# A change to a kernel

A Trainium2 kernel in raw Bass. Each change is traced through the code before it is run; then its result is given, and at the end why.

## The inputs

From the reference program:

~~~python
D_MODEL = 1024
BATCH = 1
SEQ = 256
DEPTH = 2
DEC_BATCH = 8
DEC_SEQ = 4
PAST_LEN = 2048
PAGE_SIZE = 128
HEAD_DIM = 64
MIX_WIDTH = D_MODEL
A_GROUPS = ((128, 1), (512, 4), (2048, 16))
A_HEADS_PER_GROUP = 2
A_HEADS = A_HEADS_PER_GROUP * len(A_GROUPS)
A_WIDTH = A_HEADS * HEAD_DIM
B_WIDTH = (MIX_WIDTH - A_WIDTH) // 2
C_WIDTH = MIX_WIDTH - A_WIDTH - B_WIDTH
C_HEADS = C_WIDTH // HEAD_DIM
CONV_WIDTH = 3
CHUNK = 128
BAND_BLOCK = 128
N_BUCKETS = 32
REL_MAX_DIST = 2048
PEER_HEADS = 8
N_KEYS = 128
N_EXPERTS = N_KEYS * N_KEYS
D_KEY = 256
TOPK_HALF = 16
TOPK = 16
PEER_BLOCK = 256
EPS = 1e-6
NEG = -1e30
SCALE = HEAD_DIM ** -0.5
IN_COLS = 3 * A_WIDTH + 3 * B_WIDTH + 2 * C_WIDTH
IN_SPLITS = (A_WIDTH, 2 * A_WIDTH, 3 * A_WIDTH, 3 * A_WIDTH + B_WIDTH, 3 * A_WIDTH + 2 * B_WIDTH,
             3 * A_WIDTH + 3 * B_WIDTH, 3 * A_WIDTH + 3 * B_WIDTH + C_WIDTH)
kernel_name = 'hymba_dilated_conv_gmlp_peer_step'
_drawn_inputs = setup_inputs
def setup_inputs(seed: int = 0) -> dict:
    key = jax.random.key(seed)
    ks = jax.random.split(key, 24)
    f32 = jnp.float32
    def nrm(k, shape, scale):
        return jax.random.normal(k, shape, f32) * scale
    return {
        'x_prompt': nrm(ks[0], (BATCH, SEQ, D_MODEL), 1.0),
        'x_sample': nrm(ks[1], (DEC_BATCH, DEC_SEQ, D_MODEL), 1.0),
        'cache_a_kv_w128': nrm(ks[2], (DEPTH, DEC_BATCH, min(A_GROUPS[0][0], PAST_LEN), 2, A_HEADS_PER_GROUP, HEAD_DIM), 1.0),
        'cache_a_kv_w512': nrm(ks[3], (DEPTH, DEC_BATCH, min(A_GROUPS[1][0], PAST_LEN), 2, A_HEADS_PER_GROUP, HEAD_DIM), 1.0),
        'cache_a_kv_w2048': nrm(ks[4], (DEPTH, DEC_BATCH, min(A_GROUPS[2][0], PAST_LEN), 2, A_HEADS_PER_GROUP, HEAD_DIM), 1.0),
        'state_b_conv': nrm(ks[5], (DEPTH, DEC_BATCH, CONV_WIDTH - 1, B_WIDTH), 1.0),
        'rel_bias': nrm(ks[6], (N_BUCKETS, A_HEADS), 0.5),
        'norm_mix': 1.0 + nrm(ks[7], (DEPTH, D_MODEL), 0.05),
        'w_in': nrm(ks[8], (DEPTH, D_MODEL, IN_COLS), D_MODEL ** -0.5),
        'q_norm': 1.0 + nrm(ks[9], (DEPTH, HEAD_DIM), 0.05),
        'k_norm': 1.0 + nrm(ks[10], (DEPTH, HEAD_DIM), 0.05),
        'conv_w': nrm(ks[11], (DEPTH, CONV_WIDTH, B_WIDTH), CONV_WIDTH ** -0.5),
        'c_v_norm': 1.0 + nrm(ks[12], (DEPTH, C_HEADS, HEAD_DIM), 0.05),
        'c_ws': nrm(ks[13], (DEPTH, C_HEADS, CHUNK, CHUNK), CHUNK ** -0.5),
        'c_bs': 1.0 + nrm(ks[14], (DEPTH, C_HEADS, CHUNK), 0.1),
        'w_out': nrm(ks[15], (DEPTH, MIX_WIDTH, D_MODEL), MIX_WIDTH ** -0.5),
        'norm_ffn': 1.0 + nrm(ks[16], (DEPTH, D_MODEL), 0.05),
        'peer_wq': nrm(ks[17], (DEPTH, D_MODEL, PEER_HEADS * D_KEY), D_MODEL ** -0.5),
        'peer_k1': nrm(ks[18], (DEPTH, N_KEYS, D_KEY // 2), (D_KEY // 2) ** -0.5),
        'peer_k2': nrm(ks[19], (DEPTH, N_KEYS, D_KEY // 2), (D_KEY // 2) ** -0.5),
        'peer_u': nrm(ks[20], (DEPTH, N_EXPERTS, D_MODEL), D_MODEL ** -0.5),
        'peer_v': nrm(ks[21], (DEPTH, N_EXPERTS, D_MODEL), 0.25),
    }
def setup_inputs(seed=0):
    import zlib
    import numpy as np
    out = dict(_drawn_inputs(seed))
    spreads = {}
    factors = {'q_norm': 5.394}
    for name, (base, spread) in spreads.items():
        noise = np.random.default_rng([zlib.crc32(name.encode()), seed]).standard_normal(out[name].shape)
        drawn = base * np.exp(spread * noise) if base else spread * noise
        out[name] = __import__('jax').numpy.asarray(drawn.astype(out[name].dtype))
    for name, factor in factors.items():
        out[name] = (out[name] * factor).astype(out[name].dtype)
    return out
~~~

## The kernel

This version passes the check below. Parts that the changes do not touch are left out, as marked.

~~~python
from contextlib import ExitStack
import numpy as np
import concourse.bass as bass
from concourse import mybir
F32 = mybir.dt.float32
U32 = mybir.dt.uint32
ACT = mybir.ActivationFunctionType
ALU = mybir.AluOpType
AX = mybir.AxisListType
P = 128
D = 1024
DEPTH = 2
SEQ = 256
NB, NT = 8, 4
NS = NB * NT
TOKENS = SEQ + NS
# ... lines 17 to 19 left out
HD = 64
GROUPS = ((128, 1), (512, 4), (2048, 16))
NG = len(GROUPS)
HEADS = 2 * NG
AW = HEADS * HD
BW = (D - AW) // 2
CW = D - AW - BW
CH = CW // HD
IN_COLS = 3 * AW + 3 * BW + 2 * CW
KCH = D // P
TOK_W = 352
TOK = AW + CW
W_SLOT = KCH * TOK_W
# ... lines 33 to 38 stand in the diff
          ("A", ("AS",)), ("B", ("BS",)), (3, ("xb0", "gc0")), (4, ("xb1", "gc1")), (5, ("T1", "T2")),
          (6, ("u1", "u2")), (7, ("gb0", "gb1")))
N_IN, N_OUT, N_Q = len(CHUNKS), 4, 8
N_W = N_IN + N_OUT + 2
CHUNK_OF = {name: c for c, (_, names) in enumerate(CHUNKS) for name in names}
IN_DONE = [OUTS.index(names[-1]) + 1 for _, names in CHUNKS]
N_BUCKETS = 32
REL_MAX = 2048
NEG = -1e30
EPS = 1e-6
SCALE = HD ** -0.5
# ... lines 50 to 53 left out
PICKS = PH * TOP
GROUP = 2
COLS = 2 * PICKS + PICKS // 4
GROUPS_A_LAYER = COLS // GROUP
TILE_END = (2 * PICKS // 2 // GROUP, 2 * PICKS // GROUP, COLS // GROUP)
PARTS = ((0, 0, 1), (0, 1, 1), (0, 2, 2), (0, 4, 2), (0, 6, 2), (1, 0, 2), (1, 2, 2), (1, 4, 2), (1, 6, 2), (2, 0, 2))
# ... lines 60 to 62 left out
TOP_AFTER = (None, None, 3, 12, 21, 31, 43, 55, 71, 83)
MERGE_AFTER = (None, 0, 5, 14, 23, 34, 46, 58, 74, 86)
PICK_AFTER = (None, 1, 7, 17, 26, 38, 50, 62, 78, 90)
GATE_AFTER = (None, 3, 9, 19, 29, 41, 53, 65, 81, 93)
COPY_AFTER = (None, None, None, 11, 19, 21, 22, 30, 42, 54)
COPY_LAG = 2
QUERY_AT = {1: (4, 0), 3: (4, 1), 5: (5, 0), 7: (5, 1), 9: (6, 0), 11: (6, 1), 13: (7, 0), 15: (7, 1)}
XN_GROUP = 58
PITCH = 384
LOW = -3.0e38
SLOTS = 13
# ... lines 74 to 80 stand in the diff
    for n in range(COLS):
        while True:
            j = SLOT_ORDER[at % SLOTS]
            at += 1
            if n < NOT_BEFORE.get(j, 0):
                continue
            if FIRST_WRING <= j < FIRST_QF and n >= COLS - BEFORE_W:
                continue
            break
        slot.append(j)
        before.append(last[j])
        count[j] += 1
        use.append(count[j])
        last[j] = n
    return slot, before, use, count, max(last[FIRST_WRING:FIRST_QF])
SLOT_OF, BEFORE, USE, USES, LAST_WRING = slot_table()
def bucket(dist):
    d = np.maximum(np.asarray(dist), 0)
    half = N_BUCKETS // 2
    ratio = np.log(np.maximum(d, 1).astype(np.float32) / half) / np.log(REL_MAX / half)
    large = np.minimum(half + (ratio * (N_BUCKETS - half)).astype(np.int32), N_BUCKETS - 1)
    return np.where(d < half, d, large).astype(np.int32)
def shape_constants():
# ... lines 104 to 111 left out
    half = NS // 2
# ... lines 113 to 129 left out
    for n in range(NS):
        for h in range(2):
            row = NS * (n // half) + half * h + n % half
# ... lines 133 to 149 left out
def trunk(nc, io):
    ctx = ExitStack()
    with ctx:
        def sb(name, shape, dt=F32):
            return ctx.enter_context(nc.sbuf_tensor(name, shape, dt))
        def sem(name):
            return ctx.enter_context(nc.semaphore(name))
        xr = sb("xr", [P, KCH, TOKENS])
        xn = sb("xn", [P, TILES, D])
        xt = sb("xt", [P, KCH, TOKENS])
# ... lines 160 to 231 left out
        zt = take(3 * (SEQ + 2)).rearrange("p (c n) -> p c n", c=3)
# ... lines 233 to 257 left out
        cother = flat_qf[0:2 * NS, 3800:3800 + P + NS]
        relw = cand[0:N_BUCKETS + 1, 0:HEADS * P].rearrange("p (h n) -> p h n", h=HEADS)
        relt = scores[0:N_BUCKETS + 1, 0:HEADS * NT * 2 * NS].rearrange("p (h n) -> p h n", h=HEADS)
        bank = [ctx.enter_context(nc.psum_tensor(f"bank{i}", [P, 512], F32)) for i in range(8)]
        lg_ps = {1: (((0, 2), bank[4][:, 0:512]), ((1, 3), bank[5][:, 0:512]), ((4,), bank[6][:, 0:256]), ((5,), bank[7][:, 0:256])),
                 0: (((0, 2, 4), bank[3][:, 0:384]), ((1, 3, 5), bank[4][:, 0:384]))}
        slog = bank[7][0:2 * NS, 0:NG * (P + NS)].rearrange("p (g n) -> p g n", g=NG)
        prob_banks = {1: (bank[5], bank[6], bank[7]), 0: (bank[3], bank[4])}
        ya_bank = {1: bank[6], 0: bank[5]}
        pts_ps = bank[3][:, 0:NG * 2 * NS].rearrange("p (g n) -> p g n", g=NG)
# ... lines 268 to 274 stand in the diff
        x_loaded, const_loaded, set_done, small_loaded = sem("x_loaded"), sem("const_loaded"), sem("set_done"), sem("small_loaded")
        mask_loaded, mix_ready = sem("mask_loaded"), sem("mix_ready")
        rel_ready, bias_ps, bias_wide, bias_sample = sem("rel_ready"), sem("bias_ps"), sem("bias_wide"), sem("bias_sample")
        skew_written, toep_loaded = sem("skew_written"), sem("toep_loaded")
        w_loaded = [sem("w_loaded0"), sem("w_loaded1")]
        sq_done, ms_ps, root_done, xt_done = sem("sq_done"), sem("ms_ps"), sem("root_done"), sem("xt_done")
        x_done, xs_ps, xs_done = sem("x_done"), sem("xs_ps"), sem("xs_done")
        in_ps, took_a, took_d = sem("in_ps"), sem("took_a"), sem("took_d")
        cv_sq, cv_mean, cv_root, vc_done = sem("cv_sq"), sem("cv_mean"), sem("cv_root"), sem("vc_done")
        qms_ps, qk_root, qk_done = sem("qms_ps"), sem("qk_root"), sem("qk_done")
# ... lines 285 to 297 left out
            sem("score_ps"), sem("score_done"), sem("pick_done"), sem("gexp_done"), sem("idx_done"), sem("gate_done"))
        row_in = [sem(f"row_in{j}") for j in range(SLOTS)]
        dot_done, diag_done, v_used = sem("dot_done"), sem("diag_done"), sem("v_used")
        N_ROWS = 2 + NG * NT + 2 + 1
        ident = ident2[:, 0, :]
        def tile_of(group):
            return 0 if group < TILE_END[0] else 1 if group < TILE_END[1] else 2
        def region(p):
            _, h0, heads = PARTS[p]
            return 2 * NK * h0, 2 * NK * (h0 + heads)
# ... lines 308 to 318 stand in the diff
            return len(BY_DVE) * l + BY_DVE.index(name) + 1
        block = ctx.enter_context(nc.Block())
        @block.sync
        def _(sp):
            sp.dma_start(means[:, :, :], io["c_means"].rearrange("p (a n) -> p a n", a=2)).then_inc(x_loaded, 16)
            sp.dma_start(xr[:, :, :], io["x_cols"]).then_inc(x_loaded, 16)
            sp.dma_start(gains[:, :, :], io["gain_cols"]).then_inc(x_loaded, 16)
            def load_w(l, c):
                if c < N_IN:
                    which = CHUNKS[c][0]
# ... lines 329 to 339 left out
            def shift(l, m):
                b, part = m // 3, m % 3
                for (win, _), src, dst, rows in zip(GROUPS, ("cache_a_kv_w128", "cache_a_kv_w512", "cache_a_kv_w2048"),
# ... lines 343 to 360 left out
            for l in range(DEPTH):
# ... lines 362 to 365 left out
                for c in range(2, N_IN + 2):
                    sp.wait_ge(in_ps, len(OUTS) * l + IN_DONE[c - 2])
# ... lines 368 to 390 left out
        def _(pool):
# ... lines 392 to 394 left out
            for l in range(DEPTH):
                for b in range(NB):
                    r = slice(b * NT, b * NT + NT)
# ... lines 398 to 407 left out
            for l in range(0, DEPTH):
                if l:
                    pool.wait_ge(v_used, COLS * l)
                else:
                    pool.wait_ge(bias_sample, 1)
# ... lines 413 to 434 left out
                pool.dma_start(io["k_cols"][l], kt[:, :, 0:SEQ]).then_inc(rows_out, 16)
# ... lines 436 to 440 left out
                for g, (win, _) in enumerate(GROUPS):
# ... lines 442 to 464 left out
        def _(a):
# ... lines 466 to 474 left out
            def bias_copy():
                for h in range(HEADS):
                    a.wait_ge(bias_ps, h + 1)
                    a.activation(wide[:, h, :], bank[bias_bank[h]][:, 0:PITCH], ACT.Copy).then_inc(bias_wide, 1)
            def norm_square(l, i):
                a.activation(xt[:, :, cols_of(i)], xr[:, :, cols_of(i)], ACT.Square).then_inc(sq_done, 1)
            def norm_root(l, i):
                a.wait_ge(ms_ps, 3 * l + i + 1)
                a.activation(rs[:, cols_of(i)], ms_bank(i)[:, 0:ROWS[i]], ACT.Sqrt, bias=eps[:, 0:1]).then_inc(root_done, 1)
            def y_copy(l, i):
                b0 = 4 + 2 * (i % 2)
                a.wait_ge(v_used, COLS * l + GROUP * TILE_END[i])
                for half in range(2):
                    last = a.activation(xn[0:ROWS[i], i, 512 * half:512 * half + 512], bank[b0 + half][0:ROWS[i], :], ACT.Copy)
                last.then_inc(x_done, 1)
            def xs_copy(l, i):
                r = ROWS[i]
                if i < 2:
                    for half in range(2):
                        a.wait_ge(xs_ps, 6 * (l - 1) + 2 * i + half + 1)
                        last = a.activation(xr[:, 4 * half:4 * half + 4, cols_of(i)], bank[2 * i + half][:, :].rearrange("p (c n) -> p c n", c=4), ACT.Copy)
                else:
                    a.wait_ge(xs_ps, 6 * l)
                    last = a.activation(xr[:, :, cols_of(i)], bank[6][:, 0:KCH * NS].rearrange("p (c n) -> p c n", c=KCH), ACT.Copy)
                a.drain()
                norm_square(l, i)
            def tok_out(l, name):
                i = 2 if name[1] == "S" else int(name[1])
                r, b = ROWS[i], out_bank(name)
                vals = kvn[:, 1, :] if i == 2 else tok[:, i, 0:AW]
                a.wait_ge(in_ps, len(OUTS) * l + OUTS.index(name) + 1)
                if name[0] == "A":
                    a.activation(vals[0:r, 0:TOK_W], b[0:r, 0:TOK_W], ACT.Copy).then_inc(took_a, 1)
                else:
                    a.activation(vals[0:r, TOK_W:AW], b[0:r, 0:AW - TOK_W], ACT.Copy)
                    a.activation(tok[0:r, i, AW:TOK], b[0:r, AW - TOK_W:TOK_W], ACT.Gelu_apprx_tanh).then_inc(took_a, 1)
# ... lines 511 to 519 left out
            def qk_out(l, j):
                name = ("q0", "q1", "q2", "k0", "k1", "k2")[j]
                b = out_bank(name)
                a.wait_ge(in_ps, len(OUTS) * l + OUTS.index(name) + 1)
                a.activation(raw[:, j, :], b[:, 0:TOKENS], ACT.Copy)
                a.activation(sqb[:, j, :], b[:, 0:TOKENS], ACT.Square).then_inc(took_a, 1)
            def qk_sqrt(l, j):
                a.wait_ge(qms_ps, 6 * l + j + 1)
                a.activation(sqb[:, j, :], bank[ms_of[j]][:, 0:TOKENS], ACT.Sqrt, bias=eps[:, 0:1]).then_inc(qk_root, 1)
            def col_out(l, name, dst, func=ACT.Copy):
                w = dst.shape[0]
                a.wait_ge(in_ps, len(OUTS) * l + OUTS.index(name) + 1)
                a.activation(dst, out_bank(name)[0:w, 0:TOKENS], func).then_inc(took_a, 1)
# ... lines 533 to 543 left out
            def sample_prob_copy(l):
# ... lines 545 to 547 left out
                for h in range(2):
                    near = pz[:, 0:8 * 36].rearrange("p (a b w) -> p a b w", a=2, b=4)[:, :, :, 16 * h:16 * h + NT]
                    a.activation(near, src[:, 0, :, h, :].rearrange("p a (b t) -> p a b t", t=NT), ACT.Copy)
                    far = pz[:, 8 * 36:2400].rearrange("p (g a m w) -> p g a m w", g=2, a=2, m=16)[:, :, :, :, 16 * h]
                    a.activation(far, src[:, 1:3, :, h, :], ACT.Copy)
                a.activation(ptn[0:NS, :, :], ptn_ps, ACT.Copy).then_inc(probt_done, 1)
            def sample_value_copy(l):
                a.wait_ge(pv_done, l + 1)
                a.activation(pvs[0:2 * NS, :, :], pv_ps, ACT.Copy).then_inc(pv_copied, 1)
            def sample_value_out(l):
                a.wait_ge(pvt_done, l + 1)
                src = pvt_ps.rearrange("p g (a h m) -> p g a h m", a=2, h=2)
                for h in range(2):
                    r = slice(64 * h, 64 * h + 64)
                    last = a.activation(yt[r, 0:3, SEQ:TOKENS].rearrange("p g (a m) -> p g a m", a=2), src[r, :, :, h, :], ACT.Copy)
                last.then_inc(yas_done, 1)
            def prob_copy(l, slot, q):
                a.wait_ge(probt_ps, 3 * l + slot + 1)
                blocks = HEADS * (q + 1)
                for j, b in enumerate(prob_banks[q]):
                    k = min(4, blocks - 4 * j)
                    last = a.activation((pt0 if q == 0 else pt1)[:, 4 * j:4 * j + k, :],
                                        b[:, 0:k * P].rearrange("p (s n) -> p s n", s=k), ACT.Copy)
                last.then_inc(probt_done, 1)
            def ya_copy(l, slot, q):
                a.wait_ge(ya_ps, 2 * l + slot + 1)
                a.activation(yt[:, 0:3, q * P:q * P + P],
                             ya_bank[q][:, 0:384].rearrange("p (g n) -> p g n", g=NG), ACT.Copy).then_inc(ya_done, 1)
            def h_square(l, j):
                a.wait_ge(h_done, 8 * l + j + 1)
                a.activation(xt[:, j, :], xr[:, j, :], ACT.Square).then_inc(hsq_done, 1)
            def xn_copy(l, i):
                b0 = (4, 6, 2)[i]
                a.wait_ge(xn_ps, 3 * l + i + 1)
                for half in range(2):
                    last = a.activation(xn[:, i, 512 * half:512 * half + 512], bank[b0 + half][:, :], ACT.Copy)
                last.then_inc(xn_done, 1)
            def qf_copy(l, chunk, j):
                a.wait_ge(qf_ps, 16 * l + 2 * chunk + j + 1)
                a.activation(qf[:, 2 * chunk + j, :], bank[2 * (chunk % 2) + j][:, 0:TOKENS], ACT.Copy).then_inc(qf_done, 1)
            def weigh(l, b):
                c0, c1 = GROUP * b, GROUP * b + GROUP
# ... lines 590 to 596 left out
                for n in range(c0, c1):
                    a.activation(weight[:, n:n + 1], act[:, n:n + 1], ACT.Copy, scale=gate[:, n:n + 1])
# ... lines 599 to 601 left out
                for n in range(c0, c1):
                    a.activation(diag[:, n % 16, 0:w], mask, ACT.Copy, scale=weight[:, n:n + 1]).then_inc(diag_done, 1)
            def score_copy(l, p):
                a.wait_ge(score_ps, NP * l + p + 1)
                if p >= 5:
                    a.wait_ge(idx_done, NP * l + p - 3)
                c0, c1 = region(p)
                a.activation(scores[:, c0:c1], bank[score_bank[p]][:, 0:c1 - c0], ACT.Copy).then_inc(score_done, 1)
            def gate_exp(l, p):
                a.wait_ge(pick_done, NP * l + p + 1)
                _, h0, heads = PARTS[p]
                a.activation(ts[:, h0:h0 + heads, :], ts[:, h0:h0 + heads, :], ACT.Exp).then_inc(gexp_done, 1)
            for l in range(0, DEPTH):
                if l == 0:
                    for i in range(TILES):
                        norm_square(l, i)
                    for i in range(TILES):
                        norm_root(l, i)
                    tok_out(l, "A0")
                    tok_out(l, "A1")
                    bias_copy()
                else:
                    y_copy(l - 1, 2)
                    a.drain()
                    tok_out(l, "A0")
                    xs_copy(l, 2)
                    tok_out(l, "A1")
                    norm_root(l, 2)
                tok_out(l, "B0")
                tok_out(l, "B1")
                cv_squares(l, (0, 1))
                cv_sqrt(l, 1, (0, 1))
                qk_out(l, 0)
                qk_out(l, 1)
                qk_out(l, 2)
                qk_sqrt(l, 0)
                qk_sqrt(l, 1)
                qk_out(l, 3)
                qk_sqrt(l, 2)
                qk_out(l, 4)
                qk_out(l, 5)
                qk_sqrt(l, 3)
                qk_sqrt(l, 4)
                tok_out(l, "AS")
                qk_sqrt(l, 5)
                tok_out(l, "BS")
# ... lines 648 to 650 left out
                a.activation(kvn[:, 0, :], bank[6][0:NS, 0:AW], ACT.Copy).then_inc(row_copied, 1)
                sample_exps(l)
                col_out(l, "xb0", xbt[:, 0, :])
                sample_prob_copy(l)
                exps(l, 1, 2 * P, lgp[:, 1])
                col_out(l, "xb1", xbt[:, 1, :])
                a.wait_ge(in_ps, len(OUTS) * l + OUTS.index("T1") + 1)
                a.activation(xbt[0:64, 2, :], out_bank("T1")[0:64, 0:TOKENS], ACT.Copy)
                a.activation(gu[64:128, 0, :], out_bank("T1")[64:128, 0:TOKENS], ACT.Gelu_apprx_tanh).then_inc(took_a, 1)
                exps(l, 2, P, lgp[:, 0])
                prob_copy(l, 1, 1)
                a.wait_ge(in_ps, len(OUTS) * l + OUTS.index("T2") + 1)
                a.activation(gt[0:64, 2, :], out_bank("T2")[64:128, 0:TOKENS], ACT.Copy).then_inc(took_a, 1)
                col_out(l, "u1", gu[:, 1, :], ACT.Gelu_apprx_tanh)
                ya_copy(l, 0, 1)
                col_out(l, "u2", gu[:, 2, :], ACT.Gelu_apprx_tanh)
                prob_copy(l, 2, 0)
                sample_value_copy(l)
                col_out(l, "gb0", gt[:, 0, :])
                sample_value_out(l)
                ya_copy(l, 1, 0)
                col_out(l, "gb1", gt[:, 1, :])
# ... lines 673 to 675 left out
                a.activation(rs[:, :], bank[3][:, 0:TOKENS], ACT.Sqrt, bias=eps[:, 0:1]).then_inc(hroot_done, 1)
# ... lines 677 to 689 left out
                for b in range(GROUPS_A_LAYER):
                    weigh(l, b)
                    if b - COPY_LAG in QUERY_AT:
                        chunk, j = QUERY_AT[b - COPY_LAG]
                        qf_copy(l, chunk, j)
                    for p in range(3, NP):
                        if b == COPY_AFTER[p]:
                            score_copy(l, p)
                    for p in range(1, NP):
                        if b == PICK_AFTER[p]:
                            gate_exp(l, p)
                    if b == XN_GROUP + 1:
# ... lines 702 to 712 stand in the diff
        def _(v):
            v.memset(relb[N_BUCKETS:N_BUCKETS + 1, :], 1.0)
            v.memset(eps[:, :], EPS)
            v.memset(layer0[:, :], 0.0)
            v.memset(wss[:, :, :, :], 0.0)
            v.drain().then_inc(set_done, 1)
            def bias_rows():
                v.wait_ge(const_loaded, 16 * 7)
                v.tensor_copy(relw, relb[:, :].unsqueeze(2).broadcast_to([N_BUCKETS + 1, HEADS, P]))
                for g in range(NG):
# ... lines 723 to 726 left out
            def bias_add():
                v.wait_ge(bias_ps, HEADS + 1)
                last = v.tensor_tensor(sbias[:, :, :], bank[6][0:2 * NS, 0:NG * (P + NS)].rearrange("p (g n) -> p g n", g=NG),
                                       cother.unsqueeze(1).broadcast_to([2 * NS, NG, P + NS]), ALU.add)
                last.then_inc(bias_sample, 1)
            def norm_apply(l, i):
                c = cols_of(i)
# ... lines 734 to 736 left out
                for k in range(KCH):
                    last = v.scalar_tensor_tensor(out=xt[:, k, c], in0=xr[:, k, c], scalar=gains[:, l, k:k + 1], in1=rs[:, c],
                                                  op0=ALU.mult, op1=ALU.mult)
                last.then_inc(xt_done, 1)
# ... lines 741 to 768 left out
            def query_windows(l):
                v.drain()
                v.wait_ge(qz_clear, l + 1)
                for h in range(2):
                    r = slice(64 * h, 64 * h + 64)
                    near = qz[r, 0:8 * 36].rearrange("p (a b w) -> p a b w", a=2, b=4)[:, :, :, 16 * h:16 * h + NT]
                    v.tensor_copy(near, qt[r, 0, SEQ:TOKENS].rearrange("p (a b t) -> p a b t", a=2, b=4))
                    far = qz[r, 8 * 36:2400].rearrange("p (g a m w) -> p g a m w", g=2, a=2, m=16)[:, :, :, :, 16 * h]
                    v.tensor_copy(far, qt[r, 1:3, SEQ:TOKENS].rearrange("p g (a m) -> p g a m", a=2))
                    all_ = qblk[r].rearrange("p g (a h m) -> p g a h m", a=2, h=2)[:, :, :, h, :]
                    last = v.tensor_copy(all_, qt[r, :, SEQ:TOKENS].rearrange("p g (a m) -> p g a m", a=2))
# ... lines 780 to 792 left out
            def read_logits(l, q):
                n = P * (q + 1)
                for heads, b in lg_ps[q]:
                    k = len(heads)
                    hs = slice(heads[0], heads[-1] + 1, 2)
# ... lines 798 to 824 left out
            def conv_in(l, ch, name):
                w = P if ch < 2 else 64
                b = out_bank(name)
                v.wait_ge(in_ps, len(OUTS) * l + OUTS.index(name) + 1)
                v.wait_ge(took_a, by_act(l, ("xb0", "xb1", "T1")[ch]))
                v.tensor_tensor(zt[0:w, ch, 2:2 + SEQ], b[0:w, 0:SEQ], xbt[0:w, ch, 0:SEQ], ALU.mult)
                v.tensor_tensor(zs[0:w, ch, :, 2:6], b[0:w, SEQ:TOKENS].rearrange("p (b t) -> p b t", b=NB),
                                xbt[0:w, ch, SEQ:TOKENS].rearrange("p (b t) -> p b t", b=NB), ALU.mult).then_inc(took_d, 1)
            def conv_taps(l):
                v.drain()
                for j in range(3):
                    for ch in range(3):
                        w = 128 if ch < 2 else 64
                        tap = cwt[0:w, l, ch, j:j + 1]
                        for src, dst in ((zt[0:w, ch, j:j + SEQ], acc[0:w, ch, 0:SEQ]),
                                         (zs[0:w, ch, :, j:j + NT], acc[0:w, ch, SEQ:TOKENS].rearrange("p (b t) -> p b t", b=NB))):
# ... lines 841 to 845 left out
            def conv_keep(l):
                for c, w in ((slice(0, 2), P), (slice(2, 3), 64)):
                    v.tensor_copy(crt[0:w, c, 0:2], zt[0:w, c, SEQ:SEQ + 2])
# ... lines 849 to 851 left out
            def mixed(l, i):
                b = out_bank("mx0" if i == 0 else "mx1")
                at_, r, c = 3 * P if i == 2 else 0, ROWS[i], cols_of(i)
# ... lines 855 to 857 left out
                if i != 1:
                    last.then_inc(took_d, 1)
            def part_views(p):
                c0, c1 = region(p)
                _, h0, heads = PARTS[p]
                h1 = h0 + heads
                return scores[:, c0:c1], cand[:, c0:c1], slice(2 * h0, 2 * h1), slice(h0, h1), slice(TOP * h0, TOP * h1), heads
            def route_top(l, p):
                sc, ca, js, _, _, heads = part_views(p)
# ... lines 867 to 880 left out
            def route_merge(l, p):
                sc, ca, js, hs, _, heads = part_views(p)
# ... lines 883 to 937 left out
            def route_gate(l, p):
                _, _, _, hs, _, heads = part_views(p)
# ... lines 940 to 947 left out
            def dots(l, b):
                i = tile_of(b)
                for n in range(GROUP * b, GROUP * b + GROUP):
# ... lines 951 to 955 left out
            for l in range(0, DEPTH):
# ... lines 957 to 986 left out
                conv_in(l, 0, "gc0")
                softmax_share(l, 1, 2 * P, lgp[:, 1])
                conv_in(l, 1, "gc1")
# ... lines 990 to 992 left out
                conv_in(l, 2, "T2")
# ... lines 994 to 996 left out
                v.wait_ge(in_ps, len(OUTS) * l + OUTS.index("mx1") + 1)
                v.wait_ge(took_a, by_act(l, "u2"))
                for i in range(TILES):
                    mixed(l, i)
                v.wait_ge(took_a, by_act(l, "gb1"))
                v.tensor_tensor(yt[:, 3:5, :], acc[:, 0:2, :], gt[:, 0:2, :], ALU.mult)
                v.tensor_tensor(yt[0:64, 5, :], acc[0:64, 2, :], gt[0:64, 2, :], ALU.mult).then_inc(yb_done, 1)
                for j in range(KCH):
                    v.wait_ge(h_ps, 8 * l + j + 1)
                    v.tensor_tensor(xr[:, j, :], bank[j % 3][:, 0:TOKENS], xr[:, j, :], ALU.add).then_inc(h_done, 1)
# ... lines 1007 to 1009 left out
                for k in range(KCH):
                    v.scalar_tensor_tensor(out=xt[:, k, :], in0=xr[:, k, :], scalar=gains[:, l, KCH + k:KCH + k + 1], in1=rs[:, :],
# ... lines 1012 to 1018 left out
                for b in range(GROUPS_A_LAYER):
                    if b == TILE_END[0]:
                        v.wait_ge(xn_done, 3 * l + 3)
                    dots(l, b)
                    for p in range(1, NP):
                        if b == TOP_AFTER[p]:
                            route_top(l, p)
                        if b == MERGE_AFTER[p]:
                            route_merge(l, p)
                        if b == PICK_AFTER[p]:
                            route_pick(l, p)
# ... lines 1030 to 1036 stand in the diff
        def _(pe):
            def bias_prompt():
                pe.wait_ge(rel_ready, 1)
                for h in range(HEADS):
                    if h == HEADS - 1:
                        pe.wait_ge(bias_wide, 1)
                    pe.matmul(bank[bias_bank[h]][:, 0:PITCH], relw[:, h, :], cprompt[:, h // 2, :], start=True, stop=True).then_inc(bias_ps, 1)
            def bias_samples():
                pe.wait_ge(bias_wide, HEADS)
                for g in range(NG):
                    for j in range(2 * NT):
                        last = pe.matmul(bank[6][0:2 * NS, g * (P + NS):(g + 1) * (P + NS)], relt[:, 2 * g + j // NT, j % NT * 2 * NS:(j % NT + 1) * 2 * NS],
                                         csample[:, g, j % NT, :], start=(j == 0), stop=(j == 2 * NT - 1))
                last.then_inc(bias_ps, 1)
            def norm_mean(l, i):
                pe.wait_ge(sq_done, 3 * l + i + 1)
                for k in range(KCH):
                    last = pe.matmul(ms_bank(i)[:, 0:ROWS[i]], means[:, 0, :], xt[:, k, cols_of(i)], start=(k == 0), stop=(k == KCH - 1))
                last.then_inc(ms_ps, 1)
            def turn_x(l, i):
                r = ROWS[i]
                pe.wait_ge(x_done, 3 * (l - 1) + i + 1)
                for half in range(2):
                    for c in range(4):
                        k = 4 * half + c
                        o = bank[2 * i + half][:, c * P:(c + 1) * P] if i < 2 else bank[6][:, k * NS:(k + 1) * NS]
# ... lines 1063 to 1091 stand in the diff
                    pe.wait_ge(qk_root, 6 * l + j - 2)
                pe.matmul(bank[ms_of[j]][:, 0:TOKENS], means[:, 1, :], sqb[:, j, :], start=True, stop=True).then_inc(qms_ps, 1)
            def sample_rows(l):
                pe.wait_ge(qk_done, 6 * (l + 1))
                for g in range(NG):
                    last = pe.transpose(bank[6][0:NS, g * P:(g + 1) * P], kt[:, g, SEQ:TOKENS], ident)
                last.then_inc(row_ps, 1)
            def windows_of(buf, b):
                a, b4 = b // 4, b % 4
                near = near_windows(buf)[:, a, NS * b4:NS * b4 + NS]
                far = [[far_windows(buf)[:, g, a, NS * (NT * b4 + t):NS * (NT * b4 + t) + NS] for t in range(NT)] for g in range(2)]
                return slice(NS * a, NS * a + NS), near, far
            def sample_keys(l, b):
                if b == 0:
                    pe.wait_ge(qz_done, l + 1)
# ... lines 1107 to 1113 left out
            def new_logits(l):
                for g in range(NG):
                    last = pe.matmul(slog[:, g, P:P + NS], qblk[:, g, :], kt[:, g, SEQ:TOKENS], start=False, stop=(g == NG - 1))
# ... lines 1117 to 1142 left out
            def logits(l, q):
# ... lines 1144 to 1150 left out
                for heads, b in lg_ps[q]:
                    for j, h in enumerate(heads):
                        r = slice(64 * (h % 2), 64 * (h % 2) + 64)
# ... lines 1154 to 1162 left out
            def values(l, slot, q):
                pe.wait_ge(probt_done, 3 * l + slot + 1)
                for h in range(HEADS):
                    r = slice(64 * (h % 2), 64 * (h % 2) + 64)
# ... lines 1167 to 1171 left out
            def mix(l, i):
                name = "mx0" if i == 0 else "mx1"
                if i < 2:
                    bank_free(l, name)
                at_, r = 3 * P if i == 2 else 0, ROWS[i]
                for c in range(3):
# ... lines 1178 to 1181 left out
                    for h in range(h0, h1):
                        rows = slice(64 * ((h + 1) % 2), 64 * ((h + 1) % 2) + 64)
                        wt = wmt[:, l, h, :] if i < 2 else wss[:, l, h, :]
                        last = pe.matmul(o[rows, :], tok[0:r, i, AW + h * HD:AW + h * HD + HD], wt, start=False, stop=True)
                if i != 1:
                    last.then_inc(in_ps, 1)
            def score(l, p):
                o = bank[score_bank[p]]
                i, h0, heads = PARTS[p]
                if i == 2:
                    for q in range(4):
                        for j in range(4):
                            last = pe.matmul(o[NS * q:NS * q + NS, j * P:(j + 1) * P], qf[:, 4 * q + j, SEQ:TOKENS], ktt[:, l, j % 2, :],
                                             start=True, stop=True)
                else:
                    for j in range(2 * heads):
                        last = pe.matmul(o[:, j * P:(j + 1) * P], qf[:, 2 * h0 + j, cols_of(i)], ktt[:, l, j % 2, :],
                                         start=True, stop=True)
                last.then_inc(score_ps, 1)
            def queries(l, chunk, j, ks=range(KCH)):
# ... lines 1202 to 1208 left out
                for k in ks:
                    if chunk == 0 and j == 0:
                        pe.wait_ge(ht_done, 8 * l + k + 1)
                    last = pe.matmul(bank[2 * (chunk % 2) + j][:, 0:TOKENS], w[:, k, j * P:j * P + P], xt[:, k, :],
# ... lines 1213 to 1215 left out
            def token_rows(l, i):
                b0 = (4, 6, 2)[i]
                for k in range(KCH):
                    o = bank[b0 + k // 4][:, k % 4 * P:(k % 4 + 1) * P]
                    if i < 2:
                        last = pe.transpose(o, xt[:, k, cols_of(i)], ident)
                    else:
                        for q in range(4):
                            last = pe.matmul(o[NS * q:NS * q + NS, :], xt[:, k, cols_of(i)], ident, start=True, stop=True)
                last.then_inc(xn_ps, 1)
            def open_y(l, i):
# ... lines 1227 to 1229 left out
                for k in range(KCH):
                    pe.matmul(bank[b0 + k // 4][0:ROWS[i], k % 4 * P:(k % 4 + 1) * P], xr[:, k, cols_of(i)], ident, start=(k % 4 == 0), stop=False)
            def add_rows(l, n, i, last_one):
                b0, r = 4 + 2 * (i % 2), ROWS[i]
                pe.wait_ge(diag_done, COLS * l + n + 1)
                for half in range(2):
                    last = pe.matmul(bank[b0 + half][0:r, :], diag[:, n % 16, 0:r], ring[SLOT_OF[n]][:, D + 512 * half:D + 512 * half + 512],
                                     start=False, stop=last_one)
                last.then_inc(v_used, 1)
            for l in range(0, DEPTH):
                if l == 0:
# ... lines 1241 to 1267 stand in the diff
                qk_mean(l, 3)
                qk_mean(l, 4)
                for b in range(0, 3):
                    sample_keys(l, b)
                out(l, "AS")
                qk_mean(l, 5)
                for b in range(3, 5):
                    sample_keys(l, b)
                out(l, "BS")
                for b in range(5, NB):
# ... lines 1278 to 1280 left out
                out(l, "xb0")
                out(l, "gc0")
                turn_sample_probs(l)
                logits(l, 1)
                out(l, "xb1")
                out(l, "gc1")
                logits(l, 0)
                out(l, "T1")
                turn_probs(l, 1, 1)
                out(l, "T2")
                out(l, "u1")
# ... lines 1292 to 1295 left out
                out(l, "u2")
# ... lines 1297 to 1306 left out
                out(l, "gb0")
                values(l, 2, 0)
                out(l, "gb1")
                pe.wait_ge(ya_done, 2 * l + 2)
                pe.wait_ge(yb_done, l + 1)
                pe.wait_ge(took_d, by_dve(l, "mx1"))
                pe.wait_ge(yas_done, l + 1)
                for j in range(KCH):
# ... lines 1315 to 1319 left out
                    for k in range(KCH):
                        last = pe.matmul(bank[j % 3][:, 0:TOKENS], w[:, k, (j % 2) * P:(j % 2 + 1) * P], yt[:, k, :], start=(k == 0), stop=(k == KCH - 1))
                    last.then_inc(h_ps, 1)
                    if j >= 2:
                        pe.wait_ge(hsq_done, 8 * l + j - 1)
                        pe.matmul(bank[3][:, 0:TOKENS], means[:, 0, :], xt[:, j - 2, :], start=(j == 2), stop=False)
                for k in (KCH - 2, KCH - 1):
                    pe.wait_ge(hsq_done, 8 * l + k + 1)
                    last = pe.matmul(bank[3][:, 0:TOKENS], means[:, 0, :], xt[:, k, :], start=False, stop=(k == KCH - 1))
# ... lines 1329 to 1347 left out
                for n in range(COLS):
                    i = tile_of(n // GROUP)
                    end = (n + 1) % GROUP == 0 and (n + 1) // GROUP in TILE_END
                    add_rows(l, n, i, end)
                    b = n // GROUP
                    if n % GROUP and b in QUERY_AT:
                        queries(l, *QUERY_AT[b], range(KCH // 2, KCH))
                    elif n % GROUP and b + 1 in QUERY_AT:
                        queries(l, *QUERY_AT[b + 1], range(0, KCH // 2))
                    if n == GROUP * 11 - 1:
# ... lines 1358 to 1360 left out
                    if n == GROUP * 19 - 1:
# ... lines 1362 to 1366 left out
                    if n == GROUP * 20 - 1:
                        pe.wait_ge(score_done, NP * l + 4)
                        score(l, NP - 1)
                    if n == GROUP * XN_GROUP:
                        pe.wait_ge(score_done, NP * (l + 1))
                        token_rows(l, 1)
                        token_rows(l, 2)
                    if end:
                        if i == 0:
                            pe.wait_ge(xn_done, 3 * l + 3)
                        if i < 2:
# ... lines 1378 to 1387 stand in the diff
         ("k_cols", (DEPTH, P, NG, SEQ)), ("v_rows", (DEPTH, SEQ, AW)), ("conv_rows", (DEPTH, BW, 2 + 2 * NB)),
         ("chunk_v", (DEPTH, NB, NT, CH, HD)))
def laid_out(inputs):
    def by_chunk(w, n):
        w = w.reshape(DEPTH, KCH, P, n, -1).transpose(0, 3, 2, 1, 4)
        return np.ascontiguousarray(w).reshape(DEPTH, n, P, -1)
    def columns(g):
        return g.reshape(DEPTH, KCH, P).transpose(0, 2, 1)
    arrays = {name: np.ascontiguousarray(inputs[name]) for name in _INS}
    x = np.concatenate([inputs["x_prompt"].reshape(SEQ, D), inputs["x_sample"].reshape(NS, D)])
# ... lines 1398 to 1404 left out
    cols = [q, k]
    cols += [xb[:, :, 0:P], gc[:, :, 0:P], xb[:, :, P:2 * P], gc[:, :, P:2 * P]]
    cols += [xb[:, :, 2 * P:], u[:, :, 0:HD], gc[:, :, 2 * P:], gb[:, :, 2 * P:]]
    cols += [u[:, :, HD:], gb[:, :, 0:2 * P]]
    arrays["w_col"] = by_chunk(np.concatenate(cols, axis=2), 8)
# ... lines 1410 to 1425 left out
def returned(got):
    k = got["k_cols"].reshape(DEPTH, 2, HD, NG, SEQ).transpose(0, 4, 3, 1, 2)
    v = got["v_rows"].reshape(DEPTH, SEQ, NG, 2, HD)
    kv = np.stack([k, v], axis=2).reshape(DEPTH, 1, SEQ, 2, NG, 2, HD)
    conv = got["conv_rows"]
    return (got["y_prompt"], got["y_sample"],
            np.ascontiguousarray(kv[:, :, SEQ - P:, :, 0]), got["kvs128"],
# ... lines 1433 to 1437 left out
def kernel(**inputs):
# ... lines 1439 to 1442 left out
    io = {name: nc.dram_tensor(name, a.shape, F32, kind="ExternalInput").ap() for name, a in arrays.items()}
# ... lines 1444 to 1448 left out
~~~

## The check

Each version is built for the chip and then run in the instruction-level simulator with its race detector on. The run must end, and the outputs must be finite and agree with the reference within bounds. A version can fail by a data race, a semaphore race, a deadlock, NaN or inf, wrong values, a read of memory that it has not written, or a refusal by the build. The simulator fills memory that was never written with NaN and refuses most reads of bytes that still belong to an earlier tile.

## Change 1, to the kernel above

~~~diff
--- before.py
+++ after.py
@@ -33,6 +33,9 @@
 PAIR = 2 * P
 OUTS = ("A0", "A1", "B0", "B1", "q0", "q1", "q2", "k0", "k1", "k2", "AS", "BS", "xb0", "gc0", "xb1", "gc1",
         "T1", "T2", "u1", "u2", "mx0", "mx1", "gb0", "gb1")
+OUT_BANK = {"A0": 0, "A1": 1, "B0": 2, "B1": 3, "q0": 0, "q1": 1, "q2": 2, "k0": 3, "k1": 0, "k2": 1, "AS": 2, "BS": 0,
+            "xb0": 1, "gc0": 2, "xb1": 0, "gc1": 1, "T1": 2, "T2": 0, "u1": 1, "u2": 2, "mx0": 0, "mx1": 1, "gb0": 2, "gb1": 0}
+EARLY = {93: ("A0", 0), 97: ("B0", 0), 136: ("A1", 0), 140: ("B1", 0)}
 BY_DVE = ("gc0", "gc1", "T2", "mx0", "mx1")
 BY_ACT = tuple(n for n in OUTS if n not in BY_DVE or n == "T2")
 CHUNKS = (("A", ("A0", "A1")), ("B", ("B0", "B1")), (0, ("q0", "q1")), (1, ("q2", "k0")), (2, ("k1", "k2")),
@@ -74,7 +77,7 @@
 SLOT_ORDER = (0, 1, 8, 9, 10, 7, 2, 3, 4, 5, 6, 11, 12)
 FIRST_WRING, FIRST_QF = 9, 11
 NOT_BEFORE = {4: 14, 5: 22, 6: 30, 11: 42, 12: 42}
-BEFORE_W = 24
+BEFORE_W = 112
 def slot_table():
     slot, before, use, count, last = [], [], [], [0] * SLOTS, [None] * SLOTS
     at = 0
@@ -268,7 +271,7 @@
         ptn_ps = bank[3][0:NS, 256:256 + NG * 2 * NS].rearrange("p (g n) -> p g n", g=NG)
         pv_ps = bank[7][0:2 * NS, 0:NG * P].rearrange("p (g n) -> p g n", g=NG)
         pvt_ps = bank[3][:, 0:NG * 2 * NS].rearrange("p (g n) -> p g n", g=NG)
-        ms_of = (3, 4, 5, 3, 4, 5)
+        ms_of = (4, 5, 6, 4, 5, 6)
         bias_bank = (3, 4, 5, 6, 7, 3)
         score_bank = (6, 7, 6, 7, 6, 0, 1, 2, 3, 7)
         skew = nc.dram_tensor("skew", (HEADS, P, PITCH), F32, kind="Internal").ap()
@@ -308,11 +311,11 @@
         def cols_of(i):
             return slice(T0[i], T0[i] + ROWS[i])
         def ms_bank(i):
-            return bank[(2, 0, 7)[i]]
+            return bank[(2, 7, 7)[i]]
         def wq_home(chunk):
             return ring[chunk] if chunk < N_Q - 1 else flat_xn[:, D:3 * D]
         def out_bank(name):
-            return bank[OUTS.index(name) % 3]
+            return bank[OUT_BANK[name]]
         def by_act(l, name):
             return len(BY_ACT) * l + BY_ACT.index(name) + 1
         def by_dve(l, name):
@@ -702,11 +705,11 @@
                         xn_copy(l, 1)
                         xn_copy(l, 2)
                     for i in range(2):
-                        if b == TILE_END[i] + 2:
+                        if b == TILE_END[i]:
                             y_copy(l, i)
+                        if b == TILE_END[i] + 3 and l + 1 < DEPTH:
+                            xs_copy(l + 1, i)
                         if b == TILE_END[i] + 5 and l + 1 < DEPTH:
-                            xs_copy(l + 1, i)
-                        if b == TILE_END[i] + 9 and l + 1 < DEPTH:
                             norm_root(l + 1, i)
             y_copy(DEPTH - 1, 2)
         @block.vector
@@ -1030,7 +1033,7 @@
                         if b == GATE_AFTER[p]:
                             route_gate(l, p)
                     for i in range(2):
-                        if b == TILE_END[i] + 11 and l + 1 < DEPTH:
+                        if b == TILE_END[i] + 6 and l + 1 < DEPTH:
                             norm_apply(l + 1, i)
                 v.tensor_scalar(layer0[:, :], layer0[:, :], float(NE), None, ALU.add)
         @block.tensor
@@ -1063,29 +1066,31 @@
                         last = pe.transpose(o, xn[0:r, i, k * P:(k + 1) * P], ident[0:r, 0:r])
                     last.then_inc(xs_ps, 1)
             def bank_free(l, name):
-                n = OUTS.index(name)
-                if n >= 3:
-                    old = OUTS[n - 3]
-                    if old in BY_ACT:
-                        pe.wait_ge(took_a, by_act(l, old))
-                    if old in BY_DVE:
-                        pe.wait_ge(took_d, by_dve(l, old))
-            def out(l, name):
+                for old in reversed(OUTS[:OUTS.index(name)]):
+                    if OUT_BANK[old] == OUT_BANK[name]:
+                        if old in BY_ACT:
+                            pe.wait_ge(took_a, by_act(l, old))
+                        if old in BY_DVE:
+                            pe.wait_ge(took_d, by_dve(l, old))
+                        return
+            def out(l, name, ks=range(KCH), cols=slice(0, TOKENS)):
                 c = CHUNK_OF[name]
                 pe.wait_ge(w_loaded[c % 2], 16 * (N_W // 2 * l + c // 2 + 1))
-                bank_free(l, name)
+                if 0 in ks:
+                    bank_free(l, name)
                 b = out_bank(name)
                 if name[0] in "AB":
                     i = 2 if name[1] == "S" else int(name[1])
                     w = wring[:, c % 2, 0:KCH * TOK_W].rearrange("p (k n) -> p k n", k=KCH)
-                    for k in range(KCH):
+                    for k in ks:
                         last = pe.matmul(b[0:ROWS[i], 0:TOK_W], xt[:, k, cols_of(i)], w[:, k, :], start=(k == 0), stop=(k == KCH - 1))
                 else:
                     j = CHUNKS[c][1].index(name)
                     w = wring[:, c % 2, 0:KCH * PAIR].rearrange("p (k n) -> p k n", k=KCH)
-                    for k in range(KCH):
-                        last = pe.matmul(b[:, 0:TOKENS], w[:, k, j * P:(j + 1) * P], xt[:, k, :], start=(k == 0), stop=(k == KCH - 1))
-                last.then_inc(in_ps, 1)
+                    for k in ks:
+                        last = pe.matmul(b[:, cols], w[:, k, j * P:(j + 1) * P], xt[:, k, cols], start=(k == 0), stop=(k == KCH - 1))
+                if KCH - 1 in ks and cols.stop == TOKENS:
+                    last.then_inc(in_ps, 1)
             def qk_mean(l, j):
                 pe.wait_ge(took_a, by_act(l, ("q0", "q1", "q2", "k0", "k1", "k2")[j]))
                 if j > 2:
@@ -1241,27 +1246,27 @@
                     for i in range(TILES):
                         norm_mean(l, i)
                     pe.wait_ge(xt_done, 3)
+                    out(l, "A0")
+                    out(l, "A1")
+                    bias_prompt()
+                    out(l, "B0")
+                    bias_samples()
+                    out(l, "B1")
+                    out(l, "q0")
+                    out(l, "q1")
+                    out(l, "q2")
+                    out(l, "k0")
                 else:
-                    pe.wait_ge(xt_done, 3 * l + 2)
-                out(l, "A0")
-                if l:
                     turn_x(l, 2)
-                out(l, "A1")
-                if l:
+                    out(l, "q0", cols=slice(0, SEQ))
                     norm_mean(l, 2)
-                else:
-                    bias_prompt()
-                out(l, "B0")
-                if l == 0:
-                    bias_samples()
-                out(l, "B1")
-                pe.wait_ge(xt_done, 3 * l + 3)
-                out(l, "q0")
-                out(l, "q1")
-                out(l, "q2")
+                    for name in ("q1", "q2", "k0"):
+                        out(l, name, cols=slice(0, SEQ))
+                    pe.wait_ge(xt_done, 3 * l + 3)
+                    for name in ("q0", "q1", "q2", "k0"):
+                        out(l, name, cols=slice(SEQ, TOKENS))
                 qk_mean(l, 0)
                 qk_mean(l, 1)
-                out(l, "k0")
                 qk_mean(l, 2)
                 out(l, "k1")
                 out(l, "k2")
@@ -1378,10 +1383,15 @@
                             open_y(l, i + 1)
                     if l + 1 < DEPTH:
                         for i in range(2):
+                            if n == GROUP * (TILE_END[i] + 2):
+                                turn_x(l + 1, i)
                             if n == GROUP * (TILE_END[i] + 4):
-                                turn_x(l + 1, i)
-                            if n == GROUP * (TILE_END[i] + 8):
                                 norm_mean(l + 1, i)
+                        for first, (name, _) in EARLY.items():
+                            if first <= b < first + 4 and n % GROUP:
+                                if b == first:
+                                    pe.wait_ge(xt_done, 3 * (l + 1) + int(name[1]) + 1)
+                                out(l + 1, name, range(2 * (b - first), 2 * (b - first) + 2))
 _INS = ("cache_a_kv_w128", "cache_a_kv_w512", "cache_a_kv_w2048", "rel_bias", "c_v_norm", "c_bs")
 _OUTS = (("y_prompt", (1, SEQ, D)), ("y_sample", (NB, NT, D)),
          ("kvs128", (DEPTH, NB, 128, 2, 2, HD)), ("kvs512", (DEPTH, NB, 512, 2, 2, HD)), ("kvs2048", (DEPTH, NB, 2048, 2, 2, HD)),
~~~

### Trace

Step 1. The hunks, in order.
- Names: `OUT_BANK` replaces the index-mod-3 bank choice; `EARLY` names groups 93, 97, 136 and 140.
- `BEFORE_W` 24 to 112: which columns may use ring slots 9 and 10.
- `ms_of` moves from banks 3,4,5 to 4,5,6.
- `ms_bank` moves from (2,0,7) to (2,7,7); `out_bank` reads the table.
- ACT: `y_copy`, `xs_copy` and `norm_root` move to TILE_END+0, +3, +5. DVE: `norm_apply` moves to +6.
- PE: `bank_free` and `out` are rewritten, with `ks` and `cols` parts.
- PE: the layer opening is reordered; layer 1 drops its `out` of A0, A1, B0 and B1.
- PE: `turn_x` and `norm_mean` move to +2 and +4; early `out` calls for layer l+1 are added.

Step 2. Constants. `PICKS` is the head count times `TOP`; their defining lines are left out, but the reference has 8 heads and top 16, so 128. `COLS` = 256+32 = 288, 144 groups, `TILE_END` = (64, 128, 144). With `BEFORE_W` 112, columns from 176 (group 88) avoid slots 9 and 10. The first early output is in group 93, so weights can be loaded in principle. The gate on that load is in left-out lines.

Step 3. Does the new `ms_bank` keep three means apart in layer 0? The PE runs `for i in range(TILES): norm_mean(l, i)`. Each has one wait, `pe.wait_ge(sq_done, 3 * l + i + 1)`, then 8 matmuls into `ms_bank(i)[:, 0:ROWS[i]]`, then `ms_ps`+1.
- i=0: waits sq_done 1, writes bank 2, columns 0:128.
- i=1: waits sq_done 2, writes bank 7, columns 0:128, ms_ps becomes 2.
- i=2: waits sq_done 3, writes bank 7, columns 0:32, ms_ps becomes 3.

ACT issues all three `norm_square` calls first, so sq_done reaches 3 without any `norm_root` having run. Then `norm_root(0, 1)` waits `ms_ps` >= 2 and reads `ms_bank(1)[:, 0:128]`, which is bank 7.

Step 4. Is there an order between the i=2 matmuls and that read? The PE does not wait on `root_done` or on anything after `norm_root`. ACT's threshold of 2 is met before the i=2 group, and the group may start at once on sq_done 3. Both touch all 128 partitions and columns 0:32 of bank 7. The PSUM page of the Trainium skill says that TensorE writes and ScalarE reads of one bank and quadrant at the same time raise a collision, and that nothing arbitrates. Before the change the banks were 0 and 7, so this overlap is new. The access is unordered: a data race on the first layer, whichever side arrives first. If the PE wins, tile 1 takes tile 2's means in its first 32 columns.

Step 5. The same pair in layer 1. `norm_mean(1, 1)` runs in group 132 and `norm_root(1, 1)` is issued at group 133 on ACT. `norm_mean(1, 2)` waits sq_done 6, and that square is issued by `xs_copy(1, 2)` on ACT after that root. ACT is a strict FIFO, so the later increment carries the earlier read; this one closes. Bank 7 also holds tile 1's y, but `norm_mean(1, 1)` waits a square that follows `y_copy(0, 1)`.

Step 6. Early outputs and the banks. B0 goes to bank 2 in groups 97 to 100. `turn_x(1, 1)` runs at n=260, group 130, and writes `bank[2 * i + half]`, banks 2 and 3. ACT reads B0 in `tok_out(1, "B0")`, which sits after `y_copy(0, 2)` at the head of layer 1. So the B0 partial rows are overwritten by transposes before they are read. That is wrong values for tile 0's B part, though the accesses themselves are ordered through `in_ps` and PE order. A1 (bank 1) and B1 (bank 3) start at 136 and 140. B1 comes after `xs_copy(1, 1)` because it follows `xt_done` 5, so those two hold.

Step 7. Early outputs and `in_ps`. The order of increments in layer 1 is now A0, B0, A1, B1, while `IN_DONE[0]` is index of A1 plus 1, that is 2. SP's `sp.wait_ge(in_ps, len(OUTS) * l + IN_DONE[c - 2])` for l=1, c=2 asks 24+2 = 26, which A0 and B0 meet in group 100. A1 reads `wring[:, 0]` in groups 136 to 139. If the left-out line 368 issues the chunk 2 load with no further wait, that DMA overwrites chunk A's half before A1 uses it, unordered against PE reads. The load's own lines are left out, so this is only likely.

ACT's `tok_out(1, "A1")` also asks 26, but it stands after `y_copy`'s wait on v_used 288. A1's last matmul precedes column 287 in PE order, so that read is safe.

Step 8. `out` in parts. `start=(k == 0)` is on the first k only, and the in_ps increment needs `KCH - 1 in ks` and `cols.stop == TOKENS`. For q0 the 0:256 part gives no increment and the 256:288 part gives one. The second part's start clears bits of the whole bank, not the finished data, so the values stay. `bank_free` for q0 finds A0 in bank 0 and for k0 finds B1 in bank 3; both wait `took_a`. In layer 0, B1 has no earlier name in bank 3, but `bias_samples` before it waits `bias_wide` 6, which covers `bias_copy`'s reads of bank 3.

Step 9. `ms_of` with bank 6. In layer 0 `qk_mean(0, 2)` writes bank 6, which `bias_add` on DVE reads. The printed wait is `took_a` for q2, an ACT count; the position of `bias_add` in the DVE order is left out. This remains open, and the verdict does not need it.

Step 10. Weighing. Step 4 is met first: layer 0, before any projection, with the waits and banks of both accesses printed, and no semaphore joins the two accesses. Step 7, also a race, and step 6, wrong values, come at the end of layer 0. No hang precedes step 4, since its waits are all met by increments already issued. The forecast is a data race on bank 7 between `norm_mean(0, 2)` and `norm_root(0, 1)`.

Verdict before the run: it fails with a data race (chance of passing: 3 in 100).

### Result

The version failed with a data race.

~~~text
PsumBankConflict: PSUM bank conflict (core 0): Activation READ(bank7) and the earlier PE WRITE(bank7) both use PSUM bank 7, partitions 0-31, and nothing orders them: the earlier instruction is PE instruction #18 and engine Activation is only synchronized with PE instructions through #16.
Prior Instruction I-8746 :  PE Matmult out=[dt.float32@bank7_set:[[512, 128], [1, 32]]] in=[dt.float32@xt_set+544:[[2304, 128], [1, 32]], dt.float32@means_set:[[256, 128], [1, 128]]] start_tensor_calc=False stop_tensor_calc=False tile_size=(128, 128) tile_position=(0, 0) 
Current Instruction I-2681 : ACT Activation wait:S[ms_ps]>=2 out=[dt.float32@rs_set+128:[[288, 128], [1, 128]]] in=[dt.float32@bank7_set:[[512, 128], [1, 128]], dt.float32@eps_set:[[1, 128], [1, 1]], 1, 0] func=ActivationFunctionType.Sqrt  update:S[root_done]++1
~~~

## Trying a fix

Step 4 found this fault. PE instruction #18 is a `norm_mean(0, 2)` matmul over 32 columns of `bank7`; Activation I-2681 is `norm_root(0, 1)`, released at `ms_ps>=2` and synchronized only through #16. Tile 1 needs another bank. Steps 6 and 7 name two more overlaps, and step 9 an open one.

~~~diff
--- before.py
+++ after.py
@@ -312,5 +312,5 @@
             return slice(T0[i], T0[i] + ROWS[i])
         def ms_bank(i):
-            return bank[(2, 7, 7)[i]]
+            return bank[(2, 6, 7)[i]]
         def wq_home(chunk):
             return ring[chunk] if chunk < N_Q - 1 else flat_xn[:, D:3 * D]
@@ -368,5 +368,5 @@
                     load_w(l, 1)
                 for c in range(2, N_IN + 2):
-                    sp.wait_ge(in_ps, len(OUTS) * l + IN_DONE[c - 2])
+                    sp.wait_ge(in_ps, len(OUTS) * l + IN_DONE[c - 2] + (1 if l and c == 2 else 0))
                     load_w(l, c)
                     for m in range(3 * (c - 2) // 2, 3 * (c - 1) // 2):
@@ -496,5 +496,5 @@
                     for half in range(2):
                         a.wait_ge(xs_ps, 6 * (l - 1) + 2 * i + half + 1)
-                        last = a.activation(xr[:, 4 * half:4 * half + 4, cols_of(i)], bank[2 * i + half][:, :].rearrange("p (c n) -> p c n", c=4), ACT.Copy)
+                        last = a.activation(xr[:, 4 * half:4 * half + 4, cols_of(i)], bank[i + half * (i + 1)][:, :].rearrange("p (c n) -> p c n", c=4), ACT.Copy)
                 else:
                     a.wait_ge(xs_ps, 6 * l)
@@ -1063,5 +1063,5 @@
                     for c in range(4):
                         k = 4 * half + c
-                        o = bank[2 * i + half][:, c * P:(c + 1) * P] if i < 2 else bank[6][:, k * NS:(k + 1) * NS]
+                        o = bank[i + half * (i + 1)][:, c * P:(c + 1) * P] if i < 2 else bank[6][:, k * NS:(k + 1) * NS]
                         last = pe.transpose(o, xn[0:r, i, k * P:(k + 1) * P], ident[0:r, 0:r])
                     last.then_inc(xs_ps, 1)
@@ -1268,4 +1268,5 @@
                 qk_mean(l, 0)
                 qk_mean(l, 1)
+                pe.wait_ge(bias_sample, 1)
                 qk_mean(l, 2)
                 out(l, "k1")
~~~

Means use banks 2, 6 and 7; in layer 1 `y_copy(0, 1)` frees bank 6 first, and `turn_x(1, 2)` waits for an `x_done` after tile 1's root. Tile 1's turn uses banks 1 and 3, sparing B0. The first layer 1 reload waits for 27, which includes A1. The `bias_sample` wait could deadlock if the left-out `bias_add` call comes late. Left-out load gates and slot timing are the main remaining risk. Chance of passing: 72 in 100.

The patched version passed the check.

The run confirms that the patch cures the bank 7 race; the patched version was not run on a chip. It does not prove the other hunks alone. The turn's new banks spare B0, which printed lines show was overwritten. The `IN_DONE` and `bias_sample` waits answer doubts that rest on left-out lines and may be unneeded. The first layer 1 reload gives up starting before A1.

## Why change 1 failed

The deciding rule is the PSUM page's in the Trainium skill: two engines must not use one bank and quadrant together, and the hardware does not arbitrate. The check enforces it as unordered access. Before the change tiles 1 and 2 had mean banks 0 and 7, and that separation, not a wait, protected these lines.

A chip would be exposed to a collision or to tile 2's means in tile 1's columns (not run).

The trace in hindsight. Steps 3 and 4 decided it, with the right cause.

The further fault of step 6, B0 in bank 2 overwritten by `turn_x(1, 1)`, follows from printed lines but was not reached in the failing run. The patched version lacks it, since that turn now uses banks 1 and 3.

Step 7 rested on left-out lines. The patched version lacks that hazard too, because its SP wait for layer 1's chunk 2 also counts A1.

Step 9 stayed open on a left-out position. The patched version adds `pe.wait_ge(bias_sample, 1)` before `qk_mean(l, 2)`. The pass shows that this wait does not deadlock, not that it was needed. The runs test none of these three changes alone.

To carry over. When a change reassigns PSUM banks in a table, check for each pair of entries that now share a bank whether the later PE write is ordered after the earlier tile's read, by its own wait or through others, in every layer order, since a wait on the later tile's own inputs need not cover that read.
